# A change to a kernel

A Trainium2 kernel in Tile for eight cores. Each change is traced through the code before it is run; then its result is given, and at the end why.

## The inputs

From the reference program:

~~~python
D_MODEL = 1024
BATCH = 1
SEQ = 256
DEPTH = 1
DEC_BATCH = 1
DEC_SEQ = 512
PAST_LEN = 128
MIX_WIDTH = D_MODEL
HG_HEADS = 4
HG_KEY_DIM = 128
HG_VAL_DIM = (MIX_WIDTH // 2) // HG_HEADS
HG_FWIDTH = HG_HEADS * HG_KEY_DIM
HG_WIDTH = HG_HEADS * HG_VAL_DIM
HG_CHUNK = 64
DA_HEADS = 4
DA_QK_DIM = 64
DA_VAL_DIM = 2 * DA_QK_DIM
DA_QK_WIDTH = DA_HEADS * 2 * DA_QK_DIM
DA_WIDTH = DA_HEADS * DA_VAL_DIM
ROT_DIM = DA_QK_DIM // 4
ROPE_THETA = 500000.0
Q_BLOCK = 128
N_EXPERTS = 16
CAPACITY_FACTOR = 2
D_FF = 2816
NORM_EPS = 1e-6
IN_WIDTHS = (HG_FWIDTH, HG_FWIDTH, HG_FWIDTH, HG_WIDTH, HG_WIDTH, DA_QK_WIDTH, DA_QK_WIDTH, DA_WIDTH)
IN_WIDTH = HG_FWIDTH * 3 + HG_WIDTH * 2 + DA_QK_WIDTH * 2 + DA_WIDTH
kernel_name = "hymba_hgrn2_diffattn_ec_moe_encoder"
_drawn_inputs = setup_float32
def setup_float32(seed: int = 0) -> dict:
    key = jax.random.key(0)
    ks = jax.random.split(key, 20)
    def nrm(k, shape, scale):
        return jax.random.normal(k, shape, jnp.float32) * scale
    def gain(k, shape):
        return 1.0 + 0.02 * jax.random.normal(k, shape, jnp.float32)
    return {
        "x_prompt": nrm(ks[0], (BATCH, SEQ, D_MODEL), 1.0),
        "x_sample": nrm(ks[1], (DEC_BATCH, DEC_SEQ, D_MODEL), 1.0),
        "norm1_w": gain(ks[2], (DEPTH, D_MODEL)),
        "w_in": nrm(ks[3], (DEPTH, D_MODEL, IN_WIDTH), D_MODEL ** -0.5),
        "hg_lb_fwd": nrm(ks[4], (DEPTH + 1, HG_FWIDTH), 0.1),
        "hg_lb_bwd": nrm(ks[5], (DEPTH + 1, HG_FWIDTH), 0.1),
        "hg_norm_w": gain(ks[6], (DEPTH, HG_VAL_DIM)),
        "q_norm_w": gain(ks[7], (DEPTH, DA_QK_DIM)),
        "k_norm_w": gain(ks[8], (DEPTH, DA_QK_DIM)),
        "lambda_q1": nrm(ks[9], (DEPTH, DA_QK_DIM), 0.1),
        "lambda_k1": nrm(ks[10], (DEPTH, DA_QK_DIM), 0.1),
        "lambda_q2": nrm(ks[11], (DEPTH, DA_QK_DIM), 0.1),
        "lambda_k2": nrm(ks[12], (DEPTH, DA_QK_DIM), 0.1),
        "subln_w": gain(ks[13], (DEPTH, DA_VAL_DIM)),
        "w_out": nrm(ks[14], (DEPTH, MIX_WIDTH, D_MODEL), MIX_WIDTH ** -0.5),
        "norm2_w": gain(ks[15], (DEPTH, D_MODEL)),
        "router_w": nrm(ks[16], (DEPTH, D_MODEL, N_EXPERTS), D_MODEL ** -0.5),
        "w1": nrm(ks[17], (DEPTH, N_EXPERTS, D_MODEL, D_FF), D_MODEL ** -0.5),
        "w3": nrm(ks[18], (DEPTH, N_EXPERTS, D_MODEL, D_FF), D_MODEL ** -0.5),
        "w2": nrm(ks[19], (DEPTH, N_EXPERTS, D_FF, D_MODEL), D_FF ** -0.5),
    }
def setup_float32(seed=0):
    import zlib
    import numpy as np
    out = dict(_drawn_inputs(seed))
    spreads = {}
    factors = {'hg_lb_fwd': 8.0,
     'hg_lb_bwd': 8.0,
     'hg_norm_w': 4.407,
     'q_norm_w': 3.783,
     'k_norm_w': 4.399,
     'lambda_q1': 5.688,
     'lambda_k1': 8.0,
     'subln_w': 3.867,
     'norm2_w': 4.108,
     'lambda_q2': 7.163,
     'lambda_k2': 8.0}
    for name, (base, spread) in spreads.items():
        noise = np.random.default_rng([zlib.crc32(name.encode()), seed]).standard_normal(out[name].shape)
        drawn = base * np.exp(spread * noise) if base else spread * noise
        out[name] = __import__('jax').numpy.asarray(drawn.astype(out[name].dtype))
    for name, factor in factors.items():
        out[name] = (out[name] * factor).astype(out[name].dtype)
    return out
def setup_inputs():
    return {k: jnp.asarray(v).astype(jnp.bfloat16) for k, v in setup_float32(0).items()}
~~~

## The kernel

This version passes the check below. Parts that the changes do not touch are left out, as marked.

~~~python
import math
import numpy as np
import concourse.bass as bass
from concourse import mybir
BF = mybir.dt.bfloat16
F16 = mybir.dt.float16
F32 = mybir.dt.float32
U16 = mybir.dt.uint16
ALU = mybir.AluOpType
ACT = mybir.ActivationFunctionType
AX = mybir.AxisListType
RG = [list(range(8))]
NFLY = 3
HOLD1 = 24
HOLD2 = 33
WOUT_AT = 12
EPS = 1e-6
GRP = [(0, 256), (256, 512)]
def input_shard_spec():
    e = ("core_a", "core_b", "hbm")
    return {
        "w1": (None, e, None, None),
        "w3": (None, e, None, None),
        "w2": (None, e, None, None),
        "hg_lb_fwd": (None, e),
        "hg_lb_bwd": (None, e),
    }
def _consts():
    i = np.arange(128)
    ident = np.eye(128)
# ... lines 31 to 40 left out
    iota = np.tile(np.arange(64)[None, :], (128, 1))
    tok = np.stack([128 * (j if j < 2 else j - 2) + i for j in range(6)], 1)
    return np.concatenate([ident, blk, rot, mf, mb, tri, iota, tok, np.zeros((128, 2))], 1).astype(np.float16)
def _rope():
    inv = 1.0 / (500000.0 ** (np.arange(0, 16, 2, dtype=np.float32) / np.float32(16)))
    ang = np.arange(512, dtype=np.float32)[None, :] * inv.astype(np.float32)[:, None]
    c = np.concatenate([np.cos(ang), np.cos(ang)], 0)
    s = np.concatenate([np.sin(ang), np.sin(ang)], 0)
    return np.concatenate([c, s], 1).astype(np.float32)
def kernel(tc, ins, outs):
    nc = tc.nc
    V, S, G, T, SP = nc.vector, nc.scalar, nc.gpsimd, nc.tensor, nc.sync
    SYNC = lambda: mybir.DependencyInfo(mybir.DependencyClass.Sync, mybir.DependencyReason.DATA)
    cst_d = nc.inline_tensor(_consts(), name="cst")
    rope_d = nc.inline_tensor(_rope(), name="rope")
    coef_d = nc.inline_tensor(np.array([[1, 0], [0, -1]] * 4, dtype=np.float32), name="coef")
    pid = SP.partition_id()
    x_in = [ins["x_prompt"][0], ins["x_sample"][0]]
    def xrows(t0, n):
        return x_in[0][t0:t0 + n, :] if t0 < 256 else x_in[1][t0 - 256:t0 - 256 + n, :]
    NOS = lambda: mybir.DependencyInfo(mybir.DependencyClass.NoSync, mybir.DependencyReason.DATA)
    after = lambda a, b: tc.add_manual_dep(a.ins, b.ins.name, NOS(), reason="order")
    SET6 = "natural_log_exp_and_others"
    K = 1024
    with tc.sbuf_pool(name="per", bufs=1) as per, tc.psum_pool(name="ps", bufs=8) as ps, \
            tc.sbuf_pool(name="ar", bufs=1) as ar:
        def P(shape, dt=F32):
            return ps.tile(shape, dt, tag="ps", name="ps")
        def A(name, shape, dt, kb):
            return ar.tile(shape, dt, name=name, tag=name, offset=int(kb * K))
        cst = per.tile([128, 840], F16, name="cst")
        prm = per.tile([128, 24], BF, name="prm")
        prf = per.tile([128, 24], F32, name="prf")
        idf = per.tile([128, 128], F32, name="idf")
        idb = per.tile([128, 128], BF, name="idb")
        rwf = per.tile([128, 8, 16], F32, name="rwf")
        rw = per.tile([128, 8, 16], BF, name="rw")
        aff_all = per.tile([128, 6, 17], F32, name="aff_all")
        ident = cst[:, 0:128]
        tri16 = cst[:, 640:768]
        iota64 = cst[:, 768:832]
        tokf = cst[:, 832:838]
        ones16 = per.tile([128, 128], F16, name="ones16")
        onesn = per.tile([128, 128], BF, name="onesn")
        ls = per.tile([128, 8], F32, name="ls")
        def warm(n, prev):
            pw = P([128, 512])
            last = prev
            for _ in range(n):
                m = T.matmul(pw[:], lhsT=cst[:, 0:128], rhs=cst[:, 0:512], start=True, stop=True)
                if last is not None:
                    after(m, last)
                last = m
            return last
        ring = [4 * i for i in range(25)] + [140 + 4 * i for i in range(13)]
        NS = len(ring)
# ... lines 97 to 112 left out
        def load_w(upto):
            while wptr[0] < upto:
# ... lines 115 to 118 left out
                if nm == "wo":
                    t = A(f"w{k}", [128, 2, 1024], BF, off)
                    src = ins["w_out"][0][256 * e:256 * e + 256, :].rearrange("(k p) c -> p k c", p=128)
                    dst = t[:]
                else:
                    t = A(f"w{k}", [128, 8, 256], BF, off)
                    if nm != "w2":
                        src = ins[nm][0, e][:, c * 256:(c + 1) * 256].rearrange("(kt p) c -> p kt c", p=128)
                        dst = t[:]
                    else:
                        n = 8 if part < 2 else 6
                        src = ins["w2"][0, e][part * 1024:part * 1024 + n * 128, c * 256:(c + 1) * 256].rearrange("(kt p) c -> p kt c", p=128)
                        dst = t[:, 0:n, :]
                d = SP.dma_start(out=dst, in_=src)
                for h0, trig in holds:
                    if k >= h0:
                        tc.add_manual_dep(d.ins, trig.ins.name, SYNC(), reason="after a send")
                if len(dmas) >= NFLY:
                    tc.add_manual_dep(d.ins, dmas[-NFLY].ins.name, SYNC(), reason="in flight")
# ... lines 138 to 147 left out
        G.dma_start(out=prm[:, 0:8], in_=ins["norm1_w"][0].rearrange("(k p) -> p k", p=128), allow_slow_non_contiguous=True)
# ... lines 149 to 151 left out
        G.dma_start(out=prm[0:64, 18:19], in_=ins["q_norm_w"][0].rearrange("(p o) -> p o", o=1))
        G.dma_start(out=prm[64:128, 18:19], in_=ins["k_norm_w"][0].rearrange("(p o) -> p o", o=1))
        blocks = [(512, 128), (1024, 192), (0, 0), (2048, 64), (2560, 256), (3072, 320)]
        for c0, w0 in blocks:
            SP.dma_start(out=win[:, :, w0:w0 + 64], in_=wsrc[:, :, bass.ds(pid * 64 + c0, 64)])
        for c0, w0 in [(1536, 384), (3584, 512)]:
            SP.dma_start(out=win[:, :, w0:w0 + 128], in_=wsrc[:, :, bass.ds((pid // 2) * 128 + c0, 128)])
        cosT = A("cosT", [128, 512], F32, 184)
        sinT = A("sinT", [128, 512], F32, 186)
        V.memset(cosT[:], 1.0)
        V.memset(sinT[:], 0.0)
        yo = [155.5 + 1.5 * i for i in range(8)]
        Y = {nm: A(nm, [128, 768], BF, yo[i]) for i, nm in enumerate(("K64", "Q64", "K32", "Q32", "Qd", "Kd"))}
        Sst = A("Sst", [128, 6, 128], F16, 172)
        attL = A("attL", [128, 6, 128], F16, 173.5)
        attB = A("attB", [128, 6, 128], F16, 176.5)
        qT = A("qT", [128, 768], F32, 181)
        snd = A("snd", [128, 8, 2, 96], F16, 188)
        lamt = per.tile([128, 4, 64], BF, name="lamt")
        for q, nm in enumerate(("lambda_q1", "lambda_k1", "lambda_q2", "lambda_k2")):
            G.dma_start(out=lamt[:, q, :], in_=ins[nm][0:1, :].to_broadcast([128, 64]))
        coef = per.tile([128, 2], F32, name="coef")
        G.dma_start(out=coef[:], in_=coef_d[bass.ds(G.partition_id(), 1), :].to_broadcast([128, 2]))
        for o in (0, 64):
            G.dma_start(out=cosT[o:o + 16, :], in_=rope_d[:, 0:512])
            G.dma_start(out=sinT[o:o + 16, :], in_=rope_d[:, 512:1024])
        G.dma_start(out=prm[:, 8:16], in_=ins["norm2_w"][0].rearrange("(k p) -> p k", p=128), allow_slow_non_contiguous=True)
        G.dma_start(out=prm[:, 19:20], in_=ins["hg_norm_w"][0].rearrange("(p o) -> p o", o=1))
        G.dma_start(out=prm[:, 20:21], in_=ins["subln_w"][0].rearrange("(p o) -> p o", o=1))
        G.dma_start(out=rw[:], in_=ins["router_w"][0].rearrange("(k p) e -> p k e", p=128))
        xo = A("xo", [96, 1024], BF, 102)
        for j in range(6):
            src = x_in[0][bass.ds(pid * 16 + 128 * j, 16), :] if j < 2 else x_in[1][bass.ds(pid * 16 + 128 * (j - 2), 16), :]
            SP.dma_start(out=xo[16 * j:16 * j + 16, :], in_=src)
        load_w(20)
        EE = mybir.EngineType
        ss = per.tile([128, 12], F32, name="ss")
# ... lines 189 to 192 left out
        xT = A("xT", [128, 8, 768], F16, 80)
        f_, b_ = slice(0, 64), slice(64, 128)
        lb = per.tile([128, 8], F32, name="lb")
        qs = 128.0 ** -0.5
        lpr = A("lpr", [128, 2, 64], F32, 137.5)
        sgn = per.tile([128, 2], F32, name="sgn")
        qw = per.tile([128, 1], F32, name="qw")
        bqk = per.tile([128, 3, 6], F32, name="bqk")
        dec = per.tile([128, 6], F32, name="dec")
        dg = A("dg", [128, 6, 128], F16, 141)
        vv = A("vv", [128, 6, 256], F16, 167.5)
        mx = per.tile([128, 6], F32, name="mx")
        den = per.tile([128, 6], F32, name="den")
        c128 = lambda ap: ap.rearrange("c (b m) -> c b m", m=128)
        def to_send(which, c0, n, rows=slice(0, 128)):
            j0, j1 = c0 // 128, (c0 + n) // 128
            dst = sdd[rows, :, 16 * j0:16 * j1] if which == 2 else snd[rows, :, which, 16 * j0:16 * j1]
            return dst.rearrange("c s (j p) -> c j s p", p=16)
        def tokv(ap):
            return ap.rearrange("c (j s p) -> c j s p", s=8, p=16)
        def proj(w0):
            res = [P([128, n]) for c0, n in GRP]
            for kt in range(8):
                for (c0, n), pp in zip(GRP, res):
                    T.matmul(pp[:], lhsT=win[:, kt, w0:w0 + 128], rhs=xT[:, kt, c0:c0 + n], start=kt == 0, stop=kt == 7)
            return res
        def proj1(w0, g):
            c0, n = GRP[g]
            pp = P([128, n])
            for kt in range(8):
                T.matmul(pp[:], lhsT=win[:, kt, w0:w0 + 128], rhs=xT[:, kt, c0:c0 + n], start=kt == 0, stop=kt == 7)
            return pp
        def values(j):
            pp = P([128, 2, 256])
            for i in range(2):
                for kt in range(8):
                    T.matmul(pp[:, i, :], lhsT=xT[:, kt, 128 * (j + i):128 * (j + i) + 128], rhs=win[:, kt, 384:640], start=kt == 0, stop=kt == 7)
            return pp
        with tc.manual_schedule(engines={EE.DVE, EE.Activation, EE.PE, EE.Pool}):
            V.memset(ls[:, 6:7], EPS)
            V.memset(ls[:, 7:8], 1.0)
            for nm in ("K64", "Q64", "K32", "Q32"):
                V.memset(Y[nm][:], 0.0)
            V.memset(sgn[0:64, 0:1], 1.0)
# ... lines 237 to 242 left out
            def sq(j):
                if j % 2 == 0:
                    S.activation(jka[:], xt[:, j, :], ACT.Square, accum_out=ss[:, j:j + 1])
                else:
                    V.scalar_tensor_tensor(jkv[:], xt[:, j, :], 1.0, xt[:, j, :], ALU.mult, ALU.mult, accum_out=ss[:, j:j + 1])
            def rs_(j):
                S.activation(rstd[:, j:j + 2], ss[:, j:j + 2], ACT.Ln, scale=1.0 / 1024.0, bias=ls[:, 6:7])
                S.activation(rstd[:, j:j + 2], rstd[:, j:j + 2], ACT.Exp, scale=-0.5)
            def xs_(j):
                for q in (j, j + 1):
                    V.tensor_scalar(xs[:, q, :], xt[:, q, :], rstd[:, q:q + 1], None, ALU.mult)
# ... lines 254 to 266 left out
            for jp in (0, 2, 4):
                for kt in range(8):
                    for j in (jp, jp + 1):
                        T.transpose(pts[kt][:, 128 * j:128 * j + 128], xs[:, j, 128 * kt:128 * kt + 128], ident)
            for kt in range(8):
                if kt in (1, 4, 6):
                    S.activation(xT[:, kt, :], pts[kt][:], ACT.Copy, scale=prf[:, kt:kt + 1])
                else:
                    V.tensor_scalar(xT[:, kt, :], pts[kt][:], prf[:, kt:kt + 1], None, ALU.mult)
            V.tensor_copy(prf[:, 16:19], prm[:, 16:19])
            V.tensor_sub(lb[:, 0:1], prf[:, 17:18], prf[:, 16:17])
            S.activation(lb[:, 1:2], lb[:, 0:1], ACT.Exp)
            V.tensor_scalar(lb[:, 2:3], lb[:, 1:2], 1.0, None, ALU.add)
            V.reciprocal(lb[:, 2:3], lb[:, 2:3])
            V.tensor_scalar(lb[:, 4:5], lb[:, 2:3], 1e-18, None, ALU.max)
            V.tensor_scalar(lb[:, 3:4], lb[:, 4:5], -1.0, 1.0, ALU.mult, ALU.add)
            V.tensor_scalar(lb[:, 5:6], lb[:, 3:4], qs, None, ALU.mult)
            V.tensor_scalar(lb[:, 6:7], lb[:, 3:4], -qs, None, ALU.mult)
            V.tensor_scalar(qw[0:64, :], prf[0:64, 18:19], 0.125, None, ALU.mult)
            V.tensor_copy(qw[64:128, :], prf[64:128, 18:19])
            Tf = A("Tf", [128, 769], F32, 146.5)
            Tq = A("Tq", [128, 768], F32, 119)
            G2 = A("G2", [128, 769], F32, 128)
            Z2 = A("Z2", [128, 770], F32, 131.25)
            KK = A("KK", [128, 768], BF, 134.5)
            QQ = A("QQ", [128, 768], BF, 136)
            sdd = A("sdd", [128, 8, 96], F16, 191)
# ... lines 294 to 297 left out
            qs_ = A("qsg", [128, 768], F16, 125)
            V.memset(Tf[0:64, 768:769], 0.0)
            V.memset(Tf[64:128, 0:1], 0.0)
            V.memset(Z2[:, 0:1], 0.0)
            G.tensor_copy(blkb[:], cst[:, 128:256])
            G.tensor_copy(rotf[:], cst[:, 256:384])
            G.tensor_copy(idf[:], ident)
            G.tensor_copy(idb[:], ident)
            pf = proj(128)
            for (c0, n), pp in zip(GRP, pf):
                S.activation(Tf[f_, c0:c0 + n], pp[f_, :], ACT.Exp, scale=-1.0)
                S.activation(Tf[b_, c0 + 1:c0 + n + 1], pp[b_, :], ACT.Exp, scale=-1.0)
            S.activation(Tf[:], Tf[:], ACT.Ln, bias=ls[:, 7:8])
            S.activation(Tf[:], Tf[:], ACT.Exp, scale=-1.0)
            S.activation(G2[:], Tf[:], ACT.Ln, scale=lb[:, 3:4], bias=lb[:, 4:5])
            pa = [proj1(256, 0), proj1(256, 1)]
            sa = A("sa", [128, 768], BF, 122)
            ac = A("ac", [128, 768], F16, 116)
            for (c0, n), pz in zip(GRP, pa):
                V.tensor_copy(ac[:, c0:c0 + n], pz[:])
                V.tensor_tensor(sa[:, c0:c0 + n], ac[:, c0:c0 + n], ac[:, c0:c0 + n], ALU.mult)
            lv = lamt[:].rearrange("p (a b) f -> p a b f", b=2)
            V.tensor_tensor(lpr[:], lv[:, :, 0, :], lv[:, :, 1, :], ALU.mult)
            V.tensor_reduce(ls[:, 0:2], lpr[:], AX.X, ALU.add)
            V.tensor_tensor_scan(Z2[:, 1:770], ls[:, 7:8].to_broadcast([128, 769]), G2[:], 0.0, ALU.mult, ALU.add)
            Z = Z2[:, 1:769]
            zr = lambda o: Z2[:, o:o + 768].rearrange("c (b m) -> c b m", m=128)[:, :, 0]
            rq = A("rq", [128, 768], F32, 164.5)
            qn = A("qn", [128, 768], F32, 178)
            pq = [proj1(0, 0)]
            pn = []
            for c0, n in GRP:
# ... lines 330 to 332 left out
            for (c0, n), pp in zip(GRP, pn):
                S.activation(rq[:, c0:c0 + n], pp[:], ACT.Ln, bias=ls[:, 6:7])
            for c0, n in GRP:
                S.activation(rq[:, c0:c0 + n], rq[:, c0:c0 + n], ACT.Exp, scale=-0.5)
            for (c0, n), pp in zip(GRP, pq):
                S.activation(Tq[:, c0:c0 + n], pp[:], ACT.Exp, scale=-1.0)
            D2 = A("D2", [128, 768], F32, 104)
            Dd = A("Dd", [128, 768], F32, 143.5)
            D64 = A("D64", [128, 768], F32, 137.5)
            wo_ = [146.5 + 1.5 * i for i in range(6)]
            for i, nm in ((6, "QI"), (7, "KD")):
                Y[nm] = A(nm, [128, 768], BF, yo[i])
            Wb_ = [A(f"Wt{i}", [128, 768], BF, wo_[i]) for i in range(6)]
            qr = A("qr", [128, 768], F32, 116)
            kT = A("kT", [128, 768], F32, 122)
            r32 = Z.rearrange("c (b m) -> c b m", m=32)[:, :, 16:17].to_broadcast([128, 24, 32])
            def dlev(L, D, eng):
                nb = 768 // (2 * L)
                v3 = lambda t: t[:].rearrange("c (b h l) -> c b h l", h=2, l=L)
                R = Z.rearrange("c (b m) -> c b m", m=2 * L)[:, :, L:L + 1].to_broadcast([128, nb, L])
                Z3 = Z.rearrange("c (b h l) -> c b h l", h=2, l=L)
                eng.tensor_tensor(v3(D)[:, :, 0, :], R, Z3[:, :, 0, :], ALU.subtract)
                eng.tensor_tensor(v3(D)[:, :, 1, :], Z3[:, :, 1, :], R, ALU.subtract)
            def ymul(L, Wt, Y_, src, hf):
                v3 = lambda t: t[:].rearrange("c (b h l) -> c b h l", h=2, l=L)
                V.tensor_tensor(v3(Y_)[f_, :, hf, :], v3(src)[f_, :, hf, :], v3(Wt)[f_, :, hf, :], ALU.mult)
                V.tensor_tensor(v3(Y_)[b_, :, 1 - hf, :], v3(src)[b_, :, 1 - hf, :], v3(Wt)[b_, :, 1 - hf, :], ALU.mult)
            D32 = A("D32", [128, 768], F32, 140.5)
            G.tensor_tensor(Dd[:].rearrange("c (b m) -> c b m", m=32), Z.rearrange("c (b m) -> c b m", m=32), r32, ALU.subtract)
            G.tensor_copy(bqk[f_, 0, :], zr(0)[f_])
            G.tensor_copy(bqk[f_, 1, :], Z2[f_, 128:769:128])
            G.tensor_copy(bqk[b_, 0, :], Z2[b_, 129:770:128])
            G.tensor_copy(bqk[b_, 1, :], zr(1)[b_])
            G.tensor_tensor(bqk[:, 2, :], bqk[:, 1, :], bqk[:, 0, :], ALU.subtract)
            dlev(64, D64, V)
            S.activation(Wb_[1][:], D64[:], ACT.Exp)
            S.activation(Tq[:], Tq[:], ACT.Ln, bias=ls[:, 7:8])
            S.activation(Tq[:], Tq[:], ACT.Exp, scale=-1.0)
            for (c0, n), pz in zip(GRP, pa):
                V.scalar_tensor_tensor(qn[:, c0:c0 + n], pz[:], qw[:, 0:1], rq[:, c0:c0 + n], ALU.mult, ALU.mult)
            pv0 = values(0)
            pr = []
            for c0, n in GRP:
                pr.append(P([128, n]))
                T.matmul(pr[-1][:], lhsT=rotf[:], rhs=qn[:, c0:c0 + n], start=True, stop=True)
            for c0, n in GRP:
                G.tensor_tensor(qn[:, c0:c0 + n], qn[:, c0:c0 + n], cosT[:, 0:n], ALU.mult)
            G.tensor_tensor(c128(D2[:]), c128(Z), bqk[:, 1, :].unsqueeze(2).to_broadcast([128, 6, 128]), ALU.subtract)
            dlev(32, D32, V)
            V.tensor_scalar(Dd[:], Dd[:], 85.0, -85.0, ALU.min, ALU.max)
            S.activation(Wb_[2][:], D32[:], ACT.Exp)
            S.activation(vv[:, 0:2, :], pv0[:], ACT.Copy)
            V.tensor_scalar(KK[f_, :], Tf[f_, 0:768], lb[f_, 6:7], lb[f_, 5:6], ALU.mult, ALU.add)
            V.tensor_scalar(KK[b_, :], Tf[b_, 1:769], lb[b_, 6:7], lb[b_, 5:6], ALU.mult, ALU.add)
            for (c0, n), pp in zip(GRP, pr):
                V.tensor_tensor(qr[:, c0:c0 + n], pp[:], sinT[:, 0:n], ALU.mult)
            for (c0, n), pp in zip(GRP, pq):
                V.tensor_tensor(qs_[:, c0:c0 + n], Tq[:, c0:c0 + n], pp[:], ALU.mult)
            for c0, n in GRP:
                V.tensor_tensor(qT[:, c0:c0 + n], qn[:, c0:c0 + n], qr[:, c0:c0 + n], ALU.add)
            S.activation(Wb_[4][:], Dd[:], ACT.Exp, scale=sgn[:, 1:2])
            S.activation(Wb_[3][:], Dd[:], ACT.Exp, scale=sgn[:, 0:1])
            pv2 = values(2)
            V.memset(kT[b_, :], 0.0)
            for c0, n in GRP:
                S.activation(kT[f_, c0:c0 + n], qT[b_, c0:c0 + n], ACT.Copy)
            V.tensor_copy(QQ[f_, :], qs_[f_, :])
            V.tensor_copy(QQ[b_, :], qs_[f_, :])
            D1 = A("D1", [128, 768], F32, 137.5)
            G.tensor_tensor(c128(D1[:]), c128(Z), bqk[:, 0, :].unsqueeze(2).to_broadcast([128, 6, 128]), ALU.subtract)
            S.activation(Wb_[0][:], D2[:], ACT.Exp, scale=sgn[:, 1:2])
            S.activation(vv[:, 2:4, :], pv2[:], ACT.Copy)
            pv4 = values(4)
            S.activation(dec[:], bqk[:, 2, :], ACT.Exp, scale=sgn[:, 0:1])
            S.activation(ls[:, 0:2], ls[:, 0:2], ACT.Exp)
            S.activation(vv[:, 4:6, :], pv4[:], ACT.Copy)
            ymul(64, Wb_[1], Y["K64"], KK, 0)
            ymul(64, Wb_[1], Y["Q64"], QQ, 1)
            K64, Q64, K32, Q32, Qd, Kd, QI, KD = (Y[nm] for nm in ("K64", "Q64", "K32", "Q32", "Qd", "Kd", "QI", "KD"))
            pall = A("pall", [128, 6144], F16, 104)
            kd = A("kd", [128, 6, 128], BF, 170.5)
            mF = cst[:, 384:512].bitcast(U16)
            mB = cst[:, 512:640].bitcast(U16)
            G.memset(Sst[:], 0.0)
            G.memset(attB[:], 0.0)
            G.memset(snd[0:64, :, 1, :], 0.0)
            for c0, n in GRP:
                G.tensor_copy(to_send(1, c0, n, b_), tokv(qs_[b_, c0:c0 + n]))
            def pview(g):
                c0, n = GRP[g]
                po_ = 0 if c0 else 4096
                return pall[:, po_:po_ + n // 128 * n].rearrange("p (i n) -> p i n", n=n)
            def score_mm(j):
                c0, n = GRP[j > 1]
                pp = P([128, n])
                T.matmul(pp[:], lhsT=qT[:, 128 * j:128 * j + 128], rhs=kT[:, c0:c0 + n], start=True, stop=True)
                return pp
            def score_max(j, pp):
                V.tensor_reduce(mx[:, j:j + 1], pp[:], AX.X, ALU.max, negate=True)
                S.activation(pview(int(j > 1))[:, j - (2 if j > 1 else 0), :], pp[:], ACT.Exp, bias=mx[:, j:j + 1], accum_out=den[:, j:j + 1])
            def score_scale(j):
                V.reciprocal(den[:, j:j + 1], den[:, j:j + 1])
                V.tensor_scalar(dg[:, j, :], ident, den[:, j:j + 1], ls[:, 4:5], ALU.mult, ALU.mult)
            def att_tr(g, kt, eng):
                c0, n = GRP[g]
                nt = n // 128
                pr16 = pview(g)
                pt = P([128, n], F32)
                for i in range(nt):
                    T.matmul(pt[:, 128 * i:128 * i + 128], lhsT=pr16[:, i, 128 * kt:128 * kt + 128], rhs=dg[:, c0 // 128 + i, :], start=True, stop=True)
                if eng is S:
                    S.activation(pTs[g][:, kt, :], pt[:], ACT.Copy)
                else:
                    V.tensor_copy(pTs[g][:, kt, :], pt[:])
            pTs = [pall[:, 4096 + 512:4096 + 1024].rearrange("p (i n) -> p i n", n=256), pall[:, 2048:4096].rearrange("p (i n) -> p i n", n=512)]
            def att_out(g):
                c0, n = GRP[g]
                nt = n // 128
                po = P([128, n])
                for kt in range(nt):
                    m = T.matmul(po[:], lhsT=vv[:, c0 // 128 + kt, 128:256], rhs=pTs[g][:, kt, :], start=kt == 0, stop=kt == nt - 1)
                S.activation(to_send(2, c0, n), tokv(po[:]), ACT.Copy)
                return m
            def gla_att(g):
                c0, ncol = GRP[g]
                nn, n0 = ncol // 128, c0 // 128
                pA, pF, pB = P([128, nn, 128]), P([128, nn, 128]), P([128, nn, 128])
                for i in range(nn):
                    s0 = c0 + 128 * i
                    T.matmul(pA[:, i, :], lhsT=K64[:, s0:s0 + 128], rhs=Q64[:, s0:s0 + 128], start=i == 0, stop=False, skip_group_check=True)
                    for b in range(2):
                        q0 = s0 + 64 * b
                        T.matmul(pA[64 * b:64 * b + 64, i, 64 * b:64 * b + 64], lhsT=K32[:, q0:q0 + 64], rhs=Q32[:, q0:q0 + 64], start=False, stop=i == nn - 1 and b == 1, skip_group_check=True)
                for pX, rr in ((pF, f_), (pB, b_)):
                    for i in range(nn):
                        s0 = c0 + 128 * i
                        T.matmul(pX[:, i, :], lhsT=Kd[rr, s0:s0 + 128], rhs=Qd[rr, s0:s0 + 128], start=True, stop=True)
                S.activation(attL[:, n0:n0 + nn, :], pA[:], ACT.Copy)
                V.copy_predicated(attB[:, n0:n0 + nn, :], mB.unsqueeze(1).to_broadcast([128, nn, 128]), pB[:])
                V.copy_predicated(attL[:, n0:n0 + nn, :], mF.unsqueeze(1).to_broadcast([128, nn, 128]), pF[:])
            def gla_out(g):
# ... lines 474 to 476 left out
                for i in range(nn):
                    n = n0 + i
                    cs = slice(128 * n, 128 * n + 128)
                    o_ = po[:, 128 * i:128 * i + 128]
                    T.matmul(o_, lhsT=Sst[:, n, :], rhs=QI[:, cs], start=True, stop=False)
                    T.matmul(o_, lhsT=vv[:, n, 0:128], rhs=attB[:, n, :], start=False, stop=False)
                    m = T.matmul(o_, lhsT=vv[:, n, 0:128], rhs=attL[:, n, :], start=False, stop=True)
                S.activation(to_send(0, c0, ncol), tokv(po[:]), ACT.Copy)
                return m
            load_w(HOLD1)
            p0, p1, p2 = score_mm(0), score_mm(1), score_mm(2)
            score_max(0, p0)
            score_max(1, p1)
            V.tensor_tensor(KD[:], KK[:], Wb_[0][:], ALU.mult)
            pk = P([128, 6, 128], BF)
            for n in range(6):
                T.transpose(pk[:, n, :], KD[:, 128 * n:128 * n + 128], idb[:])
            score_max(2, p2)
            p3 = score_mm(3)
            V.tensor_copy(kd[:], pk[:])
            U = {}
            for grp in ((2, 3, 4, 5), (0, 1)):
                pu = P([128, len(grp), 128])
                for i, n in enumerate(grp):
                    T.matmul(pu[:, i, :], lhsT=kd[:, n, :], rhs=vv[:, n, 0:128], start=True, stop=True)
                    U[n] = pu[:, i, :]
            score_max(3, p3)
            p4, p5 = score_mm(4), score_mm(5)
            S.activation(Wb_[5][:], D1[:], ACT.Exp, scale=sgn[:, 0:1])
            G.tensor_tensor(QI[:], QQ[:], Wb_[5][:], ALU.mult)
            ymul(32, Wb_[2], Y["K32"], KK, 0)
            ymul(32, Wb_[2], Y["Q32"], QQ, 1)
            score_max(4, p4)
            V.tensor_sub(ls[:, 2:3], ls[:, 0:1], ls[:, 1:2])
            V.tensor_scalar(ls[:, 2:3], ls[:, 2:3], 0.8 - 0.6, None, ALU.add)
            V.tensor_scalar(ls[:, 3:4], ls[:, 2:3], -1.0, None, ALU.mult)
            V.tensor_max(ls[:, 3:4], ls[:, 3:4], ls[:, 2:3])
            V.tensor_scalar(ls[:, 3:4], ls[:, 3:4], 1.0, None, ALU.add)
            V.reciprocal(ls[:, 3:4], ls[:, 3:4])
            V.scalar_tensor_tensor(ls[:, 4:5], coef[:, 1:2], ls[:, 2:3], coef[:, 0:1], ALU.mult, ALU.add)
            V.tensor_mul(ls[:, 4:5], ls[:, 4:5], ls[:, 3:4])
            V.tensor_mul(ls[:, 5:6], ls[:, 3:4], ls[:, 3:4])
            V.tensor_scalar(ls[:, 5:6], ls[:, 5:6], EPS, None, ALU.mult)
            V.tensor_tensor(Kd[:], KK[:], Wb_[4][:], ALU.mult)
            V.tensor_tensor(Qd[:], QQ[:], Wb_[3][:], ALU.mult)
            score_max(5, p5)
            for j in range(0, 5):
                score_scale(j)
            gla_att(1)
            score_scale(5)
            V.tensor_copy(Sst[f_, 3, :], U[2][f_])
            V.tensor_copy(Sst[b_, 4, :], U[5][b_])
            V.scalar_tensor_tensor(Sst[f_, 4, :], Sst[f_, 3, :], dec[f_, 3:4], U[3][f_], ALU.mult, ALU.add)
            V.scalar_tensor_tensor(Sst[b_, 3, :], Sst[b_, 4, :], dec[b_, 4:5], U[4][b_], ALU.mult, ALU.add)
            V.scalar_tensor_tensor(Sst[f_, 5, :], Sst[f_, 4, :], dec[f_, 4:5], U[4][f_], ALU.mult, ALU.add)
            V.scalar_tensor_tensor(Sst[b_, 2, :], Sst[b_, 3, :], dec[b_, 3:4], U[3][b_], ALU.mult, ALU.add)
            V.tensor_copy(Sst[f_, 1, :], U[0][f_])
            V.tensor_copy(Sst[b_, 0, :], U[1][b_])
            att_tr(0, 0, S)
            att_tr(0, 1, S)
            gla_att(0)
            att_tr(1, 0, S)
            att_tr(1, 1, V)
            att_out(0)
# ... lines 541 to 548 left out
        with tc.collective(replica_groups=RG, shared_outs=[rcv[:], rcd[:]], sems=2) as cc:
            s1_, s2_ = cc.sems
            i1 = cc.remote_dma_broadcast_einops(rcv[:], snd[:], remote_sem=s1_, rearrange="R P S k t -> S P R k t")
            i2 = cc.remote_dma_broadcast_einops(rcd[:], sdd[:], remote_sem=s2_, rearrange="R P S t -> S P R t")
            holds.append((wptr[0], cc.last_trigger))
# ... lines 554 to 562 left out
        on = A("on", [128, 4, 96], F32, 125)
        gt = A("gt", [128, 4, 96], F16, 126.5)
        cat = A("cat", [128, 8, 96], F16, 127.5)
        hf = A("hf", [96, 1024], F32, 129)
        hs = A("hs", [96, 1024], F16, 133)
        jk = A("jk", [96, 512], BF, 135)
        hT = A("hT", [128, 8, 96], F32, 136)
        sw8 = per.tile([128, 2], F32, name="sw8")
        V.tensor_scalar(sw8[:, 0:1], prf[:, 20:21], 0.8, None, ALU.mult)
        V.tensor_copy(sw8[:, 1:2], prf[:, 19:20])
        sh = per.tile([96, 4], F32, name="sh")
        po2_ = [P([96, 512]), P([96, 512])]
        def outproj(half, prev):
            for c in range(2):
                for kt in range(4 * half, 4 * half + 4):
                    m = T.matmul(po2_[c][:], lhsT=cat[:, kt, :], rhs=wtiles[("wo", kt // 2, 0, 0)][:, kt % 2, 512 * c:512 * c + 512], start=kt == 0, stop=kt == 7)
                    if prev is not None:
                        after(m, prev)
        wl = warm(3, m_last)
        for k in range(2):
            src = (r5[:, :, 0, 0, :], r5[:, :, 1, 0, :]) if k == 0 else (rd[:, :, 0, :], rd[:, :, 1, :])
            V.tensor_tensor(oc[:, k], src[0], src[1], ALU.add)
            S.activation(o2[:, k], oc[:, k], ACT.Square)
            pp = P([128, 384])
            m = T.matmul(pp[:], lhsT=onesn[:], rhs=o2[:, k].rearrange("c h t -> c (h t)"), start=True, stop=True)
            after(m, wl)
            rk = ro[:, k].rearrange("c h t -> c (h t)")
            S.activation(rk, pp[:], ACT.Ln, bias=ls[:, 6:7] if k == 0 else ls[:, 5:6])
            S.activation(rk, rk, ACT.Exp, scale=-0.5)
            if k == 0:
                G.tensor_copy(gt[64:128], r5[64:128, :, 1, 1, :])
# ... lines 594 to 601 left out
        for c in range(2):
            V.tensor_tensor(hf[:, 512 * c:512 * c + 512], po2_[c][:], xo[:, 512 * c:512 * c + 512], ALU.add)
            S.activation(jk[:], hf[:, 512 * c:512 * c + 512], ACT.Square, accum_out=sh[:, c:c + 1])
        af = per.tile([96, 17], F32, name="af")
        r2 = af[:, 16:17]
        V.tensor_tensor(sh[:, 2:3], sh[:, 0:1], sh[:, 1:2], ALU.add)
        S.activation(sh[:, 2:3], sh[:, 2:3], ACT.Ln, scale=1.0 / 1024.0, bias=ls[0:96, 6:7])
        S.activation(r2, sh[:, 2:3], ACT.Exp, scale=-0.5)
        for q in range(2):
            pt = P([128, 4, 96])
            for i in range(4):
                T.transpose(pt[:, i, :], hf[:, 512 * q + 128 * i:512 * q + 128 * i + 128], idf[0:96, 0:96])
            if q == 0:
                S.activation(hT[:, 0:4, :], pt[:], ACT.Copy)
            else:
                V.tensor_copy(hT[:, 4:8, :], pt[:])
# ... lines 618 to 621 left out
        lg = per.tile([96, 16], F32, name="lg")
        V.tensor_scalar(lg[:], pl[:], r2, None, ALU.mult)
        V.tensor_reduce(sh[:, 3:4], lg[:], AX.X, ALU.max, negate=True)
        S.activation(af[:, 0:16], lg[:], ACT.Exp, bias=sh[:, 3:4], accum_out=sh[:, 0:1])
        V.reciprocal(sh[:, 0:1], sh[:, 0:1])
        V.tensor_scalar(af[:, 0:16], af[:, 0:16], sh[:, 0:1], None, ALU.mult)
        V.tensor_scalar(hs[:], hf[:], r2, None, ALU.mult)
        idx = per.tile([128, 2], F32, name="idx")
        idxa = per.tile([128, 8, 2], F32, name="idxa")
        cch = tc.collective(replica_groups=RG, shared_outs=[aff_all[:], h_all[:], idxa[:]], sems=3)
        cc = cch.__enter__()
# ... lines 633 to 637 left out
        cc.wait_inc(s1_, i1, acquire=[aff_all[:]])
        cc.wait_inc(s2_, i2, acquire=[h_all[:]])
# ... lines 640 to 643 left out
        ao = per.tile([128, 6, 2], F32, name="ao")
        V.tensor_copy(ao[:], aff_all[:, :, bass.ds(V.partition_id() * 2, 2)])
        nao = per.tile([128, 6, 2], F32, name="nao")
        V.tensor_scalar(nao[:], ao[:], -1.0, None, ALU.mult)
        cnt = per.tile([128, 6, 2], F32, name="cnt")
        for c0, n in GRP[::-1]:
            j0, nt = c0 // 128, n // 128
            for e in range(2):
# ... lines 652 to 655 left out
                for i in range(nt):
                    j = j0 + i
                    if e == 0:
                        V.tensor_scalar(cj[i % 2][:, 0:n], pp[:], ao[:, j, e:e + 1], 0.0, ALU.is_gt, ALU.add, accum_out=cnt[:, j, e:e + 1])
                    else:
                        sg_ = S.activation(cj[2 + i % 2][:, 0:n], pp[:], ACT.Sign, bias=nao[:, j, e:e + 1], accum_out=cnt[:, j, e:e + 1])
        mk = per.tile([128, 6, 2], F16, name="mk")
        for c0, n in GRP:
# ... lines 664 to 675 left out
        sl = per.tile([128, 6, 2], F32, name="sl")
        sl16 = per.tile([128, 6, 2], F16, name="sl16")
        V.scalar_tensor_tensor(sl[:], mk[:], -1000.0, psl[:], ALU.mult, ALU.add)
        V.tensor_scalar(sl16[:], sl[:], 1000.0, None, ALU.add)
        for j0, j1, w in ((2, 6, 64), (0, 2, 32)):
            gu = Gu[:, j0:j1, 0:2 * w].rearrange("p j (e w) -> p j e w", e=2)
# ... lines 682 to 684 left out
        for dt in range(8):
# ... lines 686 to 691 left out
            if dt % 2:
                after(S.activation(xeT[:, dt], pp[:], ACT.Copy, scale=prf[:, 8 + dt:9 + dt]), presilu)
            else:
                V.tensor_scalar(xeT[:, dt], pp[:], prf[:, 8 + dt:9 + dt], None, ALU.mult)
        tg = per.tile([128, 6, 3], F16, name="tg")
        G.tensor_copy(tg[:, :, 0:1], tokf.unsqueeze(2))
        G.tensor_copy(tg[:, :, 1:3], ao[:])
        gp = per.tile([128, 2], F32, name="gp")
# ... lines 700 to 721 left out
        for e in range(2):
            for f0, nf in fg:
                p1, p3 = P([128, nf, 96]), P([128, nf, 96])
                for i in range(nf):
                    f = f0 + i
                    for pq, nm in ((p1, "w1"), (p3, "w3")):
                        w = wtiles[(nm, e, f // 2, 0)]
                        for dt in range(8):
                            T.matmul(pq[:, i, :], lhsT=w[:, dt, 128 * (f % 2):128 * (f % 2) + 128], rhs=xeT[:, dt, e, :], start=dt == 0, stop=dt == 7)
                s1 = ar.tile([128, nf, 96], F32, name="s1", tag=f"s1{e}{f0}", offset=int((133 + 1.5 * (f0 // 4 % 2)) * K))
                S.activation(s1[:], p1[:], ACT.Silu)
                V.tensor_tensor(hid[:, e, f0:f0 + nf, :], s1[:], p3[:], ALU.mult)
                done = wpos[("w3", e, (f0 + nf - 1) // 2, 0)] + 1
                nfree = 4
# ... lines 736 to 751 left out
        rinv = per.tile([128, 6], F32, name="rinv")
        V.reciprocal(rinv[:], aff_all[:, :, 16])
        for j in range(6):
            V.tensor_scalar(hres[:, j], h_all[:, j, :].rearrange("p (c r f) -> p c r f", c=4, r=8)[:, :, bass.ds(pidv, 1), :].rearrange("p c o f -> p c (o f)"), rinv[:, j:j + 1], None, ALU.mult)
        with tc.collective(replica_groups=RG, shared_outs=[t[:] for t in yas + yap + fin], sems=8) as cc:
            def down(c, e, yT):
                pp = P([128, 2, 96])
                for b in range(2):
                    for f in range(22):
                        w = wtiles[("w2", e, c, f // 8)]
                        T.matmul(pp[:, b, :], lhsT=w[:, f % 8, 128 * b:128 * b + 128], rhs=hid[:, e, f, :], start=f == 0, stop=f == 21)
                V.tensor_copy(yT[:, :, 64 * e:64 * e + 64], pp[:, :, 0:64])
                S.activation(yT[:, :, 128 + 32 * e:160 + 32 * e], pp[:, :, 64:96], ACT.Copy)
            def send(c, yT):
                ys = per.tile([128, 8, 32], F16, name=f"ys{c % 2}")
                yp = per.tile([64, 8, 32], F16, name=f"yp{c % 2}")
                pt, pq = P([128, 256], F16), P([64, 256], F16)
                for b in range(2):
                    T.transpose(pt[:, 128 * b:128 * b + 128], yT[:, b, 0:128], id16)
                    T.transpose(pq[:, 128 * b:128 * b + 128], yT[:, b, 128:192], id16)
                V.tensor_scalar(ys[:].rearrange("p s f -> p (s f)"), pt[:], gp[:, 0:1], None, ALU.mult)
                S.activation(yp[:].rearrange("p s f -> p (s f)"), pq[:], ACT.Copy, scale=gp[0:64, 1:2])
                inc = cc.remote_dma_broadcast_einops(yas[c][:], ys[:], remote_sem=cc.sems[2 * c], rearrange="R p S f -> S p R f")
                inc += cc.remote_dma_broadcast_einops(yap[c][:], yp[:], remote_sem=cc.sems[2 * c], rearrange="R p S f -> S p R f")
                cc.wait_inc(cc.sems[2 * c], inc, acquire=[yas[c][:], yap[c][:]])
            def combine(c):
# ... lines 778 to 784 left out
                rs = per.tile([128, 6, 32], BF, name=f"rs{c % 2}")
# ... lines 786 to 803 left out
~~~

## The check

Each version is built for the chip and then run in the instruction-level simulator with its race detector on. The run must end, and the outputs must be finite and agree with the reference within bounds. A version can fail by a data race, a semaphore race, a deadlock, NaN or inf, wrong values, a read of memory that it has not written, or a refusal by the build. The simulator fills memory that was never written with NaN and refuses most reads of bytes that still belong to an earlier tile. Tile gives a tile its slot at its first write; tiles of one tag take their slots in the order in which the code first writes them, while other ready work may be reordered; a deadlock over slots is found when the kernel is built.

## Change 1, to the kernel above

~~~diff
--- before.py
+++ after.py
@@ -284,7 +284,7 @@
             V.tensor_scalar(lb[:, 6:7], lb[:, 3:4], -qs, None, ALU.mult)
             V.tensor_scalar(qw[0:64, :], prf[0:64, 18:19], 0.125, None, ALU.mult)
             V.tensor_copy(qw[64:128, :], prf[64:128, 18:19])
-            Tf = A("Tf", [128, 769], F32, 146.5)
+            Tf = A("Tf", [128, 769], F32, 108)
             Tq = A("Tq", [128, 768], F32, 119)
             G2 = A("G2", [128, 769], F32, 128)
             Z2 = A("Z2", [128, 770], F32, 131.25)
@@ -307,8 +307,12 @@
             for (c0, n), pp in zip(GRP, pf):
                 S.activation(Tf[f_, c0:c0 + n], pp[f_, :], ACT.Exp, scale=-1.0)
                 S.activation(Tf[b_, c0 + 1:c0 + n + 1], pp[b_, :], ACT.Exp, scale=-1.0)
+            lv = lamt[:].rearrange("p (a b) f -> p a b f", b=2)
+            V.tensor_tensor(lpr[:], lv[:, :, 0, :], lv[:, :, 1, :], ALU.mult)
+            V.tensor_reduce(ls[:, 0:2], lpr[:], AX.X, ALU.add)
             S.activation(Tf[:], Tf[:], ACT.Ln, bias=ls[:, 7:8])
             S.activation(Tf[:], Tf[:], ACT.Exp, scale=-1.0)
+            S.activation(ls[:, 0:2], ls[:, 0:2], ACT.Exp)
             S.activation(G2[:], Tf[:], ACT.Ln, scale=lb[:, 3:4], bias=lb[:, 4:5])
             pa = [proj1(256, 0), proj1(256, 1)]
             sa = A("sa", [128, 768], BF, 122)
@@ -316,10 +320,22 @@
             for (c0, n), pz in zip(GRP, pa):
                 V.tensor_copy(ac[:, c0:c0 + n], pz[:])
                 V.tensor_tensor(sa[:, c0:c0 + n], ac[:, c0:c0 + n], ac[:, c0:c0 + n], ALU.mult)
-            lv = lamt[:].rearrange("p (a b) f -> p a b f", b=2)
-            V.tensor_tensor(lpr[:], lv[:, :, 0, :], lv[:, :, 1, :], ALU.mult)
-            V.tensor_reduce(ls[:, 0:2], lpr[:], AX.X, ALU.add)
+            G.memset(Sst[:], 0.0)
+            G.memset(attB[:], 0.0)
+            kT = A("kT", [128, 768], F32, 122)
+            G.memset(kT[b_, :], 0.0)
+            G.memset(snd[0:64, :, 1, :], 0.0)
+            G.tensor_sub(ls[:, 2:3], ls[:, 0:1], ls[:, 1:2])
+            G.tensor_scalar(ls[:, 2:3], ls[:, 2:3], 0.8 - 0.6, None, ALU.add)
+            G.tensor_scalar(ls[:, 3:4], ls[:, 2:3], -1.0, None, ALU.mult)
+            G.tensor_max(ls[:, 3:4], ls[:, 3:4], ls[:, 2:3])
+            G.tensor_scalar(ls[:, 3:4], ls[:, 3:4], 1.0, None, ALU.add)
             V.tensor_tensor_scan(Z2[:, 1:770], ls[:, 7:8].to_broadcast([128, 769]), G2[:], 0.0, ALU.mult, ALU.add)
+            V.reciprocal(ls[:, 3:4], ls[:, 3:4])
+            G.scalar_tensor_tensor(ls[:, 4:5], coef[:, 1:2], ls[:, 2:3], coef[:, 0:1], ALU.mult, ALU.add)
+            G.tensor_mul(ls[:, 4:5], ls[:, 4:5], ls[:, 3:4])
+            G.tensor_mul(ls[:, 5:6], ls[:, 3:4], ls[:, 3:4])
+            G.tensor_scalar(ls[:, 5:6], ls[:, 5:6], EPS, None, ALU.mult)
             Z = Z2[:, 1:769]
             zr = lambda o: Z2[:, o:o + 768].rearrange("c (b m) -> c b m", m=128)[:, :, 0]
             rq = A("rq", [128, 768], F32, 164.5)
@@ -344,7 +360,7 @@
                 Y[nm] = A(nm, [128, 768], BF, yo[i])
             Wb_ = [A(f"Wt{i}", [128, 768], BF, wo_[i]) for i in range(6)]
             qr = A("qr", [128, 768], F32, 116)
-            kT = A("kT", [128, 768], F32, 122)
+            qc = A("qc", [128, 768], F32, 112)
             r32 = Z.rearrange("c (b m) -> c b m", m=32)[:, :, 16:17].to_broadcast([128, 24, 32])
             def dlev(L, D, eng):
                 nb = 768 // (2 * L)
@@ -353,10 +369,10 @@
                 Z3 = Z.rearrange("c (b h l) -> c b h l", h=2, l=L)
                 eng.tensor_tensor(v3(D)[:, :, 0, :], R, Z3[:, :, 0, :], ALU.subtract)
                 eng.tensor_tensor(v3(D)[:, :, 1, :], Z3[:, :, 1, :], R, ALU.subtract)
-            def ymul(L, Wt, Y_, src, hf):
+            def ymul(L, Wt, Y_, src, hf, eng=V):
                 v3 = lambda t: t[:].rearrange("c (b h l) -> c b h l", h=2, l=L)
-                V.tensor_tensor(v3(Y_)[f_, :, hf, :], v3(src)[f_, :, hf, :], v3(Wt)[f_, :, hf, :], ALU.mult)
-                V.tensor_tensor(v3(Y_)[b_, :, 1 - hf, :], v3(src)[b_, :, 1 - hf, :], v3(Wt)[b_, :, 1 - hf, :], ALU.mult)
+                eng.tensor_tensor(v3(Y_)[f_, :, hf, :], v3(src)[f_, :, hf, :], v3(Wt)[f_, :, hf, :], ALU.mult)
+                eng.tensor_tensor(v3(Y_)[b_, :, 1 - hf, :], v3(src)[b_, :, 1 - hf, :], v3(Wt)[b_, :, 1 - hf, :], ALU.mult)
             D32 = A("D32", [128, 768], F32, 140.5)
             G.tensor_tensor(Dd[:].rearrange("c (b m) -> c b m", m=32), Z.rearrange("c (b m) -> c b m", m=32), r32, ALU.subtract)
             G.tensor_copy(bqk[f_, 0, :], zr(0)[f_])
@@ -376,7 +392,7 @@
                 pr.append(P([128, n]))
                 T.matmul(pr[-1][:], lhsT=rotf[:], rhs=qn[:, c0:c0 + n], start=True, stop=True)
             for c0, n in GRP:
-                G.tensor_tensor(qn[:, c0:c0 + n], qn[:, c0:c0 + n], cosT[:, 0:n], ALU.mult)
+                G.tensor_tensor(qc[:, c0:c0 + n], qn[:, c0:c0 + n], cosT[:, 0:n], ALU.mult)
             G.tensor_tensor(c128(D2[:]), c128(Z), bqk[:, 1, :].unsqueeze(2).to_broadcast([128, 6, 128]), ALU.subtract)
             dlev(32, D32, V)
             V.tensor_scalar(Dd[:], Dd[:], 85.0, -85.0, ALU.min, ALU.max)
@@ -389,11 +405,10 @@
             for (c0, n), pp in zip(GRP, pq):
                 V.tensor_tensor(qs_[:, c0:c0 + n], Tq[:, c0:c0 + n], pp[:], ALU.mult)
             for c0, n in GRP:
-                V.tensor_tensor(qT[:, c0:c0 + n], qn[:, c0:c0 + n], qr[:, c0:c0 + n], ALU.add)
+                V.tensor_tensor(qT[:, c0:c0 + n], qc[:, c0:c0 + n], qr[:, c0:c0 + n], ALU.add)
             S.activation(Wb_[4][:], Dd[:], ACT.Exp, scale=sgn[:, 1:2])
             S.activation(Wb_[3][:], Dd[:], ACT.Exp, scale=sgn[:, 0:1])
             pv2 = values(2)
-            V.memset(kT[b_, :], 0.0)
             for c0, n in GRP:
                 S.activation(kT[f_, c0:c0 + n], qT[b_, c0:c0 + n], ACT.Copy)
             V.tensor_copy(QQ[f_, :], qs_[f_, :])
@@ -404,18 +419,16 @@
             S.activation(vv[:, 2:4, :], pv2[:], ACT.Copy)
             pv4 = values(4)
             S.activation(dec[:], bqk[:, 2, :], ACT.Exp, scale=sgn[:, 0:1])
-            S.activation(ls[:, 0:2], ls[:, 0:2], ACT.Exp)
             S.activation(vv[:, 4:6, :], pv4[:], ACT.Copy)
-            ymul(64, Wb_[1], Y["K64"], KK, 0)
+            ymul(64, Wb_[1], Y["K64"], KK, 0, G)
             ymul(64, Wb_[1], Y["Q64"], QQ, 1)
             K64, Q64, K32, Q32, Qd, Kd, QI, KD = (Y[nm] for nm in ("K64", "Q64", "K32", "Q32", "Qd", "Kd", "QI", "KD"))
             pall = A("pall", [128, 6144], F16, 104)
             kd = A("kd", [128, 6, 128], BF, 170.5)
             mF = cst[:, 384:512].bitcast(U16)
             mB = cst[:, 512:640].bitcast(U16)
-            G.memset(Sst[:], 0.0)
-            G.memset(attB[:], 0.0)
-            G.memset(snd[0:64, :, 1, :], 0.0)
+            ymul(32, Wb_[2], Y["K32"], KK, 0, G)
+            G.tensor_tensor(KD[:], KK[:], Wb_[0][:], ALU.mult)
             for c0, n in GRP:
                 G.tensor_copy(to_send(1, c0, n, b_), tokv(qs_[b_, c0:c0 + n]))
             def pview(g):
@@ -430,9 +443,9 @@
             def score_max(j, pp):
                 V.tensor_reduce(mx[:, j:j + 1], pp[:], AX.X, ALU.max, negate=True)
                 S.activation(pview(int(j > 1))[:, j - (2 if j > 1 else 0), :], pp[:], ACT.Exp, bias=mx[:, j:j + 1], accum_out=den[:, j:j + 1])
-            def score_scale(j):
+            def score_scale(j, eng=V):
                 V.reciprocal(den[:, j:j + 1], den[:, j:j + 1])
-                V.tensor_scalar(dg[:, j, :], ident, den[:, j:j + 1], ls[:, 4:5], ALU.mult, ALU.mult)
+                eng.tensor_scalar(dg[:, j, :], ident, den[:, j:j + 1], ls[:, 4:5], ALU.mult, ALU.mult)
             def att_tr(g, kt, eng):
                 c0, n = GRP[g]
                 nt = n // 128
@@ -487,12 +500,13 @@
             p0, p1, p2 = score_mm(0), score_mm(1), score_mm(2)
             score_max(0, p0)
             score_max(1, p1)
-            V.tensor_tensor(KD[:], KK[:], Wb_[0][:], ALU.mult)
+            ymul(32, Wb_[2], Y["Q32"], QQ, 1)
             pk = P([128, 6, 128], BF)
+            score_max(2, p2)
+            p3 = score_mm(3)
             for n in range(6):
                 T.transpose(pk[:, n, :], KD[:, 128 * n:128 * n + 128], idb[:])
-            score_max(2, p2)
-            p3 = score_mm(3)
+            V.tensor_tensor(Kd[:], KK[:], Wb_[4][:], ALU.mult)
             V.tensor_copy(kd[:], pk[:])
             U = {}
             for grp in ((2, 3, 4, 5), (0, 1)):
@@ -501,37 +515,25 @@
                     T.matmul(pu[:, i, :], lhsT=kd[:, n, :], rhs=vv[:, n, 0:128], start=True, stop=True)
                     U[n] = pu[:, i, :]
             score_max(3, p3)
+            V.tensor_tensor(Qd[:], QQ[:], Wb_[3][:], ALU.mult)
             p4, p5 = score_mm(4), score_mm(5)
             S.activation(Wb_[5][:], D1[:], ACT.Exp, scale=sgn[:, 0:1])
             G.tensor_tensor(QI[:], QQ[:], Wb_[5][:], ALU.mult)
-            ymul(32, Wb_[2], Y["K32"], KK, 0)
-            ymul(32, Wb_[2], Y["Q32"], QQ, 1)
             score_max(4, p4)
-            V.tensor_sub(ls[:, 2:3], ls[:, 0:1], ls[:, 1:2])
-            V.tensor_scalar(ls[:, 2:3], ls[:, 2:3], 0.8 - 0.6, None, ALU.add)
-            V.tensor_scalar(ls[:, 3:4], ls[:, 2:3], -1.0, None, ALU.mult)
-            V.tensor_max(ls[:, 3:4], ls[:, 3:4], ls[:, 2:3])
-            V.tensor_scalar(ls[:, 3:4], ls[:, 3:4], 1.0, None, ALU.add)
-            V.reciprocal(ls[:, 3:4], ls[:, 3:4])
-            V.scalar_tensor_tensor(ls[:, 4:5], coef[:, 1:2], ls[:, 2:3], coef[:, 0:1], ALU.mult, ALU.add)
-            V.tensor_mul(ls[:, 4:5], ls[:, 4:5], ls[:, 3:4])
-            V.tensor_mul(ls[:, 5:6], ls[:, 3:4], ls[:, 3:4])
-            V.tensor_scalar(ls[:, 5:6], ls[:, 5:6], EPS, None, ALU.mult)
-            V.tensor_tensor(Kd[:], KK[:], Wb_[4][:], ALU.mult)
-            V.tensor_tensor(Qd[:], QQ[:], Wb_[3][:], ALU.mult)
             score_max(5, p5)
-            for j in range(0, 5):
-                score_scale(j)
+            for j in range(0, 4):
+                score_scale(j, G)
+            score_scale(4)
             gla_att(1)
             score_scale(5)
             V.tensor_copy(Sst[f_, 3, :], U[2][f_])
-            V.tensor_copy(Sst[b_, 4, :], U[5][b_])
+            G.tensor_copy(Sst[b_, 4, :], U[5][b_])
             V.scalar_tensor_tensor(Sst[f_, 4, :], Sst[f_, 3, :], dec[f_, 3:4], U[3][f_], ALU.mult, ALU.add)
-            V.scalar_tensor_tensor(Sst[b_, 3, :], Sst[b_, 4, :], dec[b_, 4:5], U[4][b_], ALU.mult, ALU.add)
+            G.scalar_tensor_tensor(Sst[b_, 3, :], Sst[b_, 4, :], dec[b_, 4:5], U[4][b_], ALU.mult, ALU.add)
             V.scalar_tensor_tensor(Sst[f_, 5, :], Sst[f_, 4, :], dec[f_, 4:5], U[4][f_], ALU.mult, ALU.add)
-            V.scalar_tensor_tensor(Sst[b_, 2, :], Sst[b_, 3, :], dec[b_, 3:4], U[3][b_], ALU.mult, ALU.add)
+            G.scalar_tensor_tensor(Sst[b_, 2, :], Sst[b_, 3, :], dec[b_, 3:4], U[3][b_], ALU.mult, ALU.add)
             V.tensor_copy(Sst[f_, 1, :], U[0][f_])
-            V.tensor_copy(Sst[b_, 0, :], U[1][b_])
+            G.tensor_copy(Sst[b_, 0, :], U[1][b_])
             att_tr(0, 0, S)
             att_tr(0, 1, S)
             gla_att(0)
~~~

### Trace

1. Hunks in order.
   - `Tf` moves from offset 146.5 to 108 KiB in `ar`.
   - The lambda product and reduce move before the `Ln` over `Tf`; the `Exp` on `ls[:, 0:2]` moves up after the second `Tf` pass.
   - Memsets of `Sst`, `attB`, `kT[b_]` and `snd[0:64, :, 1, :]` move up on Pool; the `ls` chain moves up, mostly onto Pool, with `V.reciprocal` left on Vector.
   - `kT` (122) is declared earlier; a new tile `qc` (112, 3 KiB) receives the cosine product; `qT` reads `qc`.
   - `ymul` takes an engine; the K64 and K32 forms and `KD` go to Pool.
   - `score_scale` takes an engine; j 0 to 3 scale `dg` on Pool.
   - Transposes into `pk`, and the `Kd`, `Qd` and Q32 products, are reordered on PE and Vector.
   - Four backward-half state updates of `Sst[b_, ...]` move from Vector to Pool, with inputs from `U`.

2. `Tf` at 108. 769 fp32 elements are 3076 bytes, so it covers 108 to about 111.004 KiB. `xT` starts at 80 and holds 8 * 768 * 2 = 12288 bytes, ending at 92. `xo` runs from 102 to 104. `D2` takes 104 to 107, `qc` 112 to 115, `ac` 116 to 117.5. Does `Tf` overlap a living neighbour? `pall` starts at 104 and holds 12288 bytes, ending at 116, so it covers `Tf`, `D2` and `qc`. The last `Tf` reads are the two `KK` lines, before `pall` is declared; `D2` is last read by the `Wb_[0]` Exp and `qc` by the `qT` add, both before the first `score_max` write. The overlap is ordered old readers, then new writer, in code order. What else occupied 108 earlier stands in left-out lines (`xt` among them) and is not guessed at.

3. `kT` at 122 covers 122 to 125. `sa` is bf16 [128, 768] there, 1.5 KiB, to 123.5. Now `G.memset(kT[b_, :], 0.0)` comes before `pq = [proj1(0, 0)]`. Does a later line still need `sa`? Both `sa` writes come before the memset in the code. Its reader would be the sum of squares feeding `pn`, in the loop whose body is left out (lines 330 to 332). That loop follows the memset. If it reads `sa` as matmul moving data, the first write of `kT` stands ahead of that read in the code. The printed lines show `sa` written and no printed reader; `pn` results go into `Ln` as a variance, which points to such a read, but the body is unseen. This remains a serious possibility rather than a shown fault.

4. The `ls` chain. `ls[:, 0:2]` is written by `V.tensor_reduce`, then exponentiated by ScalarE, then read by `G.tensor_sub`, in that order. `ls[:, 6:7]` and `ls[:, 7:8]` are set by memset first. `ls[:, 3:4]` passes from Pool to `V.reciprocal` and back; Tile's dependency tracking puts semaphores across those engines. `coef` was loaded by a Pool DMA earlier. `ls[:, 4:5]` is ready before any `score_scale`. All operands are SBUF, so this place closes.

5. `qc` and the Pool products. `qc` is written for (0, 256) and (256, 512), both `GRP` pairs, covering columns 0 to 767, and the `qT` add reads the same ranges. `KK` is written before the K64 and K32 products; `Wb_[1]`, `Wb_[2]` and `Wb_[0]` each have their `Exp` before use. `KD` is written on Pool before the six transposes read it. The Y tiles for K64 and K32 were zeroed, then half-filled as before. Names, bytes and memory agree here.

6. `score_scale(j, G)`, j = 0 to 3. `eng.tensor_scalar(dg[:, j, :], ident, den[:, j:j + 1], ls[:, 4:5], ALU.mult, ALU.mult)`: `dg` is an `A` tile, `ident` a view of `cst`, `den` and `ls` are `per` tiles. Every operand is SBUF, and the `den` reciprocal stays on Vector just before. No PSUM appears on Pool in this hunk.

7. The `Sst` updates. Where does `U` live? The loop writes `pu = P([128, len(grp), 128])`, and `P` returns `ps.tile(shape, dt, tag="ps", name="ps")`, with `ps` opened by `tc.psum_pool(name="ps", bufs=8)`. Then `U[n] = pu[:, i, :]`.
   - First group (2, 3, 4, 5): four fp32 blocks of 512 bytes, 2048 bytes, one bank. U[2] is block 0, U[5] block 3.
   - Second group (0, 1): 1024 bytes in another bank. U[1] is block 1.
   So `U` holds PSUM views; `kd` is a copy of `pk`, not of `pu`.

8. Now the added lines. `G.tensor_copy(Sst[b_, 4, :], U[5][b_])` runs on `nc.gpsimd` (`G = nc.gpsimd`) with the PSUM source at partitions 64 to 127, block 3. Next, `G.scalar_tensor_tensor(Sst[b_, 3, :], Sst[b_, 4, :], dec[b_, 4:5], U[4][b_], ...)` takes `U[4]` as its second tensor; then `U[3]` feeds `Sst[b_, 2, :]`; last, `G.tensor_copy(Sst[b_, 0, :], U[1][b_])`. All four read PSUM from Pool. Before the change each was a Vector instruction, and VectorE can read PSUM.

9. Is that legal by any route? The Trainium skill's page on PSUM states that GpSimd has no PSUM read or write port and that a GpSimd operation with a PSUM operand fails the back end's verifier. Engine choice cannot rescue it: `G` names the engine outright and is not the engine-agnostic `nc.any`. The instructions are emitted unconditionally, on every core, with no branch around them. The refusal therefore needs no particular timing.

10. Remaining places. `pk` now takes its slot before `score_max(2, p2)`; live PSUM tiles near there are p0, p1, p2, pk and p3, five of eight, and p0 and p1 are already consumed by their `score_max`. Then `pu` twice, p4 and p5 follow; `pk` is freed by the `kd` copy and p2, p3 by their maxima, so no slot cycle appears in these printed lines. The other Pool additions (`memset`, `tensor_sub`, `tensor_max`, `ymul`) touch only SBUF.

11. Weighing. The possible clash of `sa` and `kT` depends on unseen lines 330 to 332, and would surface in tile handling. The four Pool reads of `U` in PSUM are certain on every schedule and concern operand legality, which is met when the kernel is built, before any run in the simulator. The forecast is that the build refuses the kernel at a GpSimd instruction with a PSUM operand, most likely `G.tensor_copy(Sst[b_, 4, :], U[5][b_])`.

Verdict before the run: the build refuses it (chance of passing: 3 in 100).

### Result

The version was refused by the build.

~~~text
AssertionError: tensor_tensor on nc.gpsimd: max with in0 dt.float32, in1 dt.float32 and out dt.float32 has no Pool-engine datapath: with a floating-point out the Pool engine runs only pow, or add, subtract and mult on floating-point inputs (neuron-cc: NCC_IBIR766 "the Pool engine only supports pow/add/subtract/mult for float TensorTensor", or NCC_IXCG966 / NCC_IXCG083 when in0 is a 32- or 64-bit integer); use nc.vector.tensor_tensor
~~~

## Why change 1 failed

Another version passed the same check. Against the failing version:

~~~diff
--- before.py
+++ after.py
@@ -327,12 +327,11 @@
             G.memset(snd[0:64, :, 1, :], 0.0)
             G.tensor_sub(ls[:, 2:3], ls[:, 0:1], ls[:, 1:2])
             G.tensor_scalar(ls[:, 2:3], ls[:, 2:3], 0.8 - 0.6, None, ALU.add)
-            G.tensor_scalar(ls[:, 3:4], ls[:, 2:3], -1.0, None, ALU.mult)
-            G.tensor_max(ls[:, 3:4], ls[:, 3:4], ls[:, 2:3])
-            G.tensor_scalar(ls[:, 3:4], ls[:, 3:4], 1.0, None, ALU.add)
             V.tensor_tensor_scan(Z2[:, 1:770], ls[:, 7:8].to_broadcast([128, 769]), G2[:], 0.0, ALU.mult, ALU.add)
+            V.scalar_tensor_tensor(ls[:, 3:4], ls[:, 2:3], -1.0, ls[:, 2:3], ALU.mult, ALU.max)
+            V.tensor_scalar(ls[:, 3:4], ls[:, 3:4], 1.0, None, ALU.add)
             V.reciprocal(ls[:, 3:4], ls[:, 3:4])
-            G.scalar_tensor_tensor(ls[:, 4:5], coef[:, 1:2], ls[:, 2:3], coef[:, 0:1], ALU.mult, ALU.add)
+            V.scalar_tensor_tensor(ls[:, 4:5], coef[:, 1:2], ls[:, 2:3], coef[:, 0:1], ALU.mult, ALU.add)
             G.tensor_mul(ls[:, 4:5], ls[:, 4:5], ls[:, 3:4])
             G.tensor_mul(ls[:, 5:6], ls[:, 3:4], ls[:, 3:4])
             G.tensor_scalar(ls[:, 5:6], ls[:, 5:6], EPS, None, ALU.mult)
@@ -526,14 +525,14 @@
             score_scale(4)
             gla_att(1)
             score_scale(5)
-            V.tensor_copy(Sst[f_, 3, :], U[2][f_])
-            G.tensor_copy(Sst[b_, 4, :], U[5][b_])
+            S.activation(Sst[f_, 3, :], U[2][f_], ACT.Copy)
+            S.activation(Sst[b_, 4, :], U[5][b_], ACT.Copy)
             V.scalar_tensor_tensor(Sst[f_, 4, :], Sst[f_, 3, :], dec[f_, 3:4], U[3][f_], ALU.mult, ALU.add)
-            G.scalar_tensor_tensor(Sst[b_, 3, :], Sst[b_, 4, :], dec[b_, 4:5], U[4][b_], ALU.mult, ALU.add)
+            V.scalar_tensor_tensor(Sst[b_, 3, :], Sst[b_, 4, :], dec[b_, 4:5], U[4][b_], ALU.mult, ALU.add)
             V.scalar_tensor_tensor(Sst[f_, 5, :], Sst[f_, 4, :], dec[f_, 4:5], U[4][f_], ALU.mult, ALU.add)
-            G.scalar_tensor_tensor(Sst[b_, 2, :], Sst[b_, 3, :], dec[b_, 3:4], U[3][b_], ALU.mult, ALU.add)
-            V.tensor_copy(Sst[f_, 1, :], U[0][f_])
-            G.tensor_copy(Sst[b_, 0, :], U[1][b_])
+            V.scalar_tensor_tensor(Sst[b_, 2, :], Sst[b_, 3, :], dec[b_, 3:4], U[3][b_], ALU.mult, ALU.add)
+            S.activation(Sst[f_, 1, :], U[0][f_], ACT.Copy)
+            S.activation(Sst[b_, 0, :], U[1][b_], ACT.Copy)
             att_tr(0, 0, S)
             att_tr(0, 1, S)
             gla_att(0)
~~~

The call that stops the build is `G.tensor_max(ls[:, 3:4], ls[:, 3:4], ls[:, 2:3])`, which change 1 moved from `V` to `G`. `ls` is declared `per.tile([128, 8], F32, name="ls")`, so both inputs and the output are float32, matching the message: "max with in0 dt.float32, in1 dt.float32 and out dt.float32". The message does not quote the line. Of the Pool calls that the diff adds, it is the only one that can be a float `tensor_tensor` max.

The deciding rule comes from the message: with a floating-point output, Pool `tensor_tensor` runs only pow, or add, subtract and mult on floating-point inputs. In the kernel before the change the same line was `V.tensor_max`; the Vector engine protected it.

The repair cures it. `V.scalar_tensor_tensor(ls[:, 3:4], ls[:, 2:3], -1.0, ls[:, 2:3], ALU.mult, ALU.max)` computes the same absolute value on Vector, and the add of 1.0 follows there.

A second illegality lies later in the code: four `G` instructions read `U`, a view of a PSUM tile. The PSUM page of the Trainium skill says GpSimd cannot touch PSUM. The build stopped before them, so their refusal was not run. The repair gives that work to `S.activation` and `V.scalar_tensor_tensor`.

On a chip. The build refuses this version, so no program exists and nothing reaches a chip.

The trace in hindsight. The forecast was right. It was reached by a wrong cause: steps 7 to 9 decided it on the PSUM reads of `U`, while the build stopped earlier at the float max. Those reads are a real second fault by the PSUM page; the passing version does not have them.

Step 4, "so this place closes", is false: the chain contains the refused `G.tensor_max`. Step 10 named `tensor_max` but tested only its memory.

Step 10, "`pk` now takes its slot before `score_max(2, p2)`", is false: its first write, the transposes, follows `p3 = score_mm(3)`.

Step 11, "most likely `G.tensor_copy(Sst[b_, 4, :], U[5][b_])`", is false: the message names max.

Step 3 rested on left-out lines; the passing version keeps the early `kT` memset, which settles that doubt for the simulator.

To carry over. When arithmetic moves from Vector to Pool, check the ALU operation and dtypes of each moved call as well as its memory: a float `tensor_tensor` max is refused on Pool even with every operand in SBUF, and a PSUM operand is barred there too.
